# A change to a kernel

A Trainium2 kernel in Tile. Each change is traced through the code before it is run; then its result is given, and at the end why.

## The inputs

From the reference program:

~~~python
D_MODEL = 2048
BATCH = 1
SEQ = 512
DEPTH = 1
D_MIX = D_MODEL
D_RNN = D_MIX // 2
RNN_BLOCKS = 16
RNN_BLOCK = D_RNN // RNN_BLOCKS
CONV_WIDTH = 4
LRU_C = 8.0
MLA_HEADS = 8
QK_NOPE = 128
QK_ROPE = 64
V_HEAD = 128
D_ATT = MLA_HEADS * V_HEAD
Q_LORA = 512
KV_LORA = 512
ROPE_THETA = 10000.0
Q_BLOCK = 128
EPS = 1e-6
IN_SPLITS = (D_RNN, D_RNN, Q_LORA, KV_LORA, QK_ROPE, D_ATT)
D_IN = D_RNN + D_RNN + Q_LORA + KV_LORA + QK_ROPE + D_ATT
ADA_SCALE = 0.5
PLE_DIM = 256
A_HEADS = 16
A_KV_GROUPS = 4
A_REP = A_HEADS // A_KV_GROUPS
HEAD_DIM = 64
A_WIDTH = A_HEADS * HEAD_DIM
A_KV_WIDTH = A_KV_GROUPS * HEAD_DIM
CMP_LEN = 32
CMP_STRIDE = 16
CMP_RATIO = CMP_LEN // CMP_STRIDE
SEL_BLOCK = 64
SEL_TOP_N = 16
WINDOW = 512
FORCE_BONUS = 1000.0
B_WIDTH = D_MODEL // 2
B_GROUPS = 8
B_GROUP_DIM = B_WIDTH // B_GROUPS
B_CHUNK = 128
N_BRANCHES = 2
NEG = -1e30
IN_WIDTH = int(sum(IN_SPLITS_2))
SPLIT_IDX = [int(c) for c in np.cumsum(IN_SPLITS_2)[:-1]]
def setup_inputs(seed=0):
    out = dict(first_inputs(seed))
    for name, value in second_inputs(seed + 1).items():
        if name != "x":
            out[name + "_2"] = value
    return out
def setup_inputs(seed=0):
    import zlib
    import numpy as np
    out = dict(_drawn_inputs(seed))
    spreads = {}
    factors = {'b_ada': 5.397,
     'conv_b': 8.0,
     'b_rg_a': 64.0,
     'b_rg_x': 58.193,
     'q_a_norm': 8.0,
     'w_uq': 3.67,
     'kv_a_norm': 8.0,
     'q_norm_nope': 8.0,
     'q_norm_rope': 8.0,
     'k_norm_nope': 8.0,
     'k_norm_rope': 8.0,
     'norm_g_2': 2.845,
     'cmp_pe_k_2': 8.0,
     'cmp_w1_k_2': 4.585,
     'cmp_w2_k_2': 4.825,
     'cmp_pe_v_2': 28.473,
     'ln_v_g_2': 8.0,
     'ln_v_b_2': 32.836,
     'sgu_b_2': 6.259}
    for name, (base, spread) in spreads.items():
        noise = np.random.default_rng([zlib.crc32(name.encode()), seed]).standard_normal(out[name].shape)
        drawn = base * np.exp(spread * noise) if base else spread * noise
        out[name] = __import__('jax').numpy.asarray(drawn.astype(out[name].dtype))
    for name, factor in factors.items():
        out[name] = (out[name] * factor).astype(out[name].dtype)
    return out
~~~

## The kernel

This version passes the check below. Parts that the changes do not touch are left out, as marked.

~~~python
from contextlib import ExitStack
import numpy as np
import concourse.bass as bass
import concourse.tile as tile
from concourse import mybir
F32 = mybir.dt.float32
F32R = mybir.dt.float32r
I32 = mybir.dt.int32
AF = mybir.ActivationFunctionType
OP = mybir.AluOpType
AX = mybir.AxisListType
S = 512
D = 2048
TB = S // 128
KT = D // 128
EPS = 1e-6
# ... lines 17 to 27 left out
GATEN = 0
# ... lines 29 to 33 left out
def consts():
# ... lines 35 to 40 left out
    end = np.arange(32) * 16 + 31
    ok = (t >= end[None, None, :]) & (np.arange(32) < 31)
# ... lines 43 to 46 left out
    hi = ((slope.view(np.uint32) + np.uint32(0x800)) & np.uint32(0xFFFFF000)).view(np.float32)
    lo = slope - hi
# ... lines 49 to 52 left out
    for o, n, pos in ((512, 512, np.arange(S)), (1024, 128, np.tile(end, 4))):
# ... lines 54 to 56 left out
    r[0::2, 1152:1168] = hi
    r[1::2, 1152:1168] = lo
    return {"cst": c, "rws": r}
ROWS = (("b_ada", 48), ("conv_w", 32), ("conv_b", 8), ("b_rg_a", 8), ("b_rg_x", 8), ("lam", 8), ("qa", 4), ("kva", 4),
        ("qnn", 1), ("knn", 1), ("normg", 16), ("pe_k", 16), ("pe_v", 16))
WHERE = {}
NCOL = 0
for _n, _c in ROWS:
    WHERE[_n] = NCOL
    NCOL += _c
PARTS = {0: ((0, 2, 2), (2, 8, 1), (8, 16, 1)), 8: ((0, 2, 2), (2, 8, 1), (8, 16, 1)), 16: ((0, 4, 2), (4, 8, 2), (8, 16, 1))}
# ... lines 68 to 74 stand in the diff
    def cut(ks, c0, c1, n):
        return [(k0, k1, (c, c + n)) for c in range(c0, c1, n) for k0, k1 in ks]
    w_in = [(0, 2, (0, 256)), (0, 2, (1024, 1280))]
    w_in += [(2 * g, 2 * g + 2, (0, 256), (1024, 1280)) for g in range(1, 8)]
    w_in += [(k0, k1, (c0 + j * 128, c0 + (j + n) * 128))
             for m0, c0 in SEGS for k0, k1, n in PARTS[m0] for j in range(0, 8, n) if m0 + j not in EARLY]
# ... lines 81 to 88 stand in the diff
        "w_up_b_2": cut(rows(8, 8), 0, D, 128), "w_out_2": cut(rows(KT, 8), 0, D, 128),
        "w_ple_2": cut(rows(2, 2), 0, D, 512), "w_ple_gate_2": gate}
BLOCKS = blocks()
AT = {}
for _n, _bs in BLOCKS.items():
    _o = 0
    for _b in _bs:
        AT[_n, _b] = _o
        _o += (_b[1] - _b[0]) * 128 * sum(c1 - c0 for c0, c1 in _b[2:])
def pack(w, bs):
    w = w.reshape(-1, 128, w.shape[-1])
    return np.concatenate([np.concatenate([w[k0:k1, :, c0:c1] for c0, c1 in cs], 2).transpose(1, 0, 2).reshape(-1)
                           for k0, k1, *cs in bs])
def layout(inputs):
# ... lines 103 to 106 left out
    rows = np.concatenate([a.pop(names[n]).reshape(c, 128) for n, c in ROWS])
    a["cols"] = rows.T
    a["xT"] = a.pop("x")[0].T
    a["pT"] = a.pop("p_2")[0, 0].T
    a["pos"] = a.pop("positions")[0].reshape(TB, 128).T
# ... lines 112 to 115 left out
    w = a.pop("w_ada")[0].reshape(128, 16, 3, D)
# ... lines 117 to 120 left out
class Clock:
    def __init__(self):
        self.t = dict(PE=0.0, V=0.0, A=0.0, G=0.0, Q=0.0, pipe=0.0)
        self.ready = {}
        self.cold = 0.0
# ... lines 126 to 139 left out
    def dma(self, eng, out, in_):
        t = max(self.t[eng], self.ready.get(in_.tensor.name, 0.0))
        self.t[eng] = t + (0.6 if eng != "G" else 1.0)
        n = 4.0 * np.prod(out.shape)
        self.t["pipe"] = max(self.t["pipe"], t + 0.6) + n / 360e3
        self.ready[out.tensor.name] = self.t["pipe"] + 2.0
    def known(self, a):
        return self.ready.get(a.tensor.name, 0.0)
class Sides:
    def __init__(self, clock, width):
        self.clock, self.width = clock, width
        self.active, self.queue = [], []
    def enqueue(self, g):
        self.queue.append(g)
    def spawn(self, g, wide=False):
        self.active.append([g, wide, (), 0.0])
    def late(self, e):
        return max([self.clock.known(a) for a in e[2]], default=0.0)
    def advance(self, e):
        try:
            r = next(e[0]) or ()
# ... lines 161 to 165 left out
    def admit(self):
        wide = sum(1 for e in self.active if e[1])
        while self.queue and wide < self.width:
            self.spawn(self.queue.pop(0), True)
            wide += 1
    def pump(self):
        self.admit()
        t = self.clock.t
# ... lines 174 to 178 left out
                    break
                if e not in self.active or max(t["V"], t["A"]) > t["PE"] + BACKLOG:
                    break
                if self.late(e) > t["PE"] + SLACK + e[3]:
                    break
                self.advance(e)
    def until(self, done):
        while not done():
            self.advance(min(self.active, key=self.late))
    def drain(self):
        self.admit()
# ... lines 190 to 197 stand in the diff
    V, A, T, G, Q = nc.vector, nc.scalar, nc.tensor, nc.gpsimd, nc.sync
    cp = ctx.enter_context(tc.tile_pool(name="cp", bufs=1))
    mp = ctx.enter_context(tc.tile_pool(name="mp", bufs=28))
    sp = ctx.enter_context(tc.tile_pool(name="sp", bufs=NSLOT))
    wp = ctx.enter_context(tc.tile_pool(name="wp", bufs=NW))
    pp = ctx.enter_context(tc.tile_pool(name="pp", bufs=8, space=bass.MemoryType.PSUM))
    dp = ctx.enter_context(tc.tile_pool(name="dp", bufs=1, space=bass.MemoryType.DRAM))
    clock = Clock()
    def slot(shape, name, dt=F32):
        return sp.tile(shape, dt, name=name, tag="s", padded_shape=None)
    def wslot(shape, name, dt=F32):
        return wp.tile(shape, dt, name=name, tag="w")
    def bank(name="ps", shape=(128, 512)):
        return pp.tile(list(shape), F32, name=name, tag="p")
    def small(name, n=16):
        return mp.tile([128, n], F32, name=name, tag="m")
    def dram(name, shape=(128, 512)):
        return dp.tile(list(shape), F32, name=name, tag=name)
    def f(ap):
        return ap.bitcast(F32)
    def size(a):
        return float(np.prod(a.shape[1:]))
# ... lines 220 to 223 left out
    def tt(o, a, b, op):
        V.tensor_tensor(o, a, b, op=op)
        clock.note("V", 0.07 + size(o) * 1.04e-3, [o], [a, b])
    def gtt(o, a, b, op):
        G.tensor_tensor(o, a, b, op=op)
        clock.note("G", 0.16 + size(o) * 2.08e-3, [o], [a, b])
    def ts(o, a, s1, s2, op0, op1=None):
        if op1 is None:
            V.tensor_scalar(o, a, s1, None, op0=op0)
        else:
            V.tensor_scalar(o, a, s1, s2, op0=op0, op1=op1)
        clock.note("V", 0.07 + per_lane(s1, s2) + size(o) * (1.04e-3 if psum(a) else 0.52e-3), [o], [a, s1, s2])
    def vcopy(o, a):
        V.tensor_copy(o, a)
        clock.note("V", 0.07 + size(o) * (1.04e-3 if psum(a) else 0.52e-3), [o], [a])
    def stt(o, a, s, b, op0, op1, **k):
        V.scalar_tensor_tensor(o, a, s, b, op0=op0, op1=op1, **k)
        clock.note("V", 0.07 + per_lane(s) + size(o) * 1.04e-3, [o, *k.values()], [a, s, b])
    def reduce(o, a, op, **k):
        V.tensor_reduce(o, a, AX.X, op, **k)
        clock.note("V", 0.07 + size(a) * 1.04e-3, [o], [a])
    def recip(o, a):
        V.reciprocal(o, a)
        clock.note("V", 0.07 + size(o) * 8e-3, [o], [a])
    def act(o, a, fn=AF.Identity, **k):
        A.activation(o, a, fn, **k)
        n = sum(isinstance(x, bass.AP) for x in k.values())
        clock.note("A", (0.05 if psum(a) else 0.095) + 0.093 * n + size(a) * 0.835e-3,
                   [o] + ([k["accum_out"]] if "accum_out" in k else []), [a, *k.values()])
    def mm(o, l, r, start, stop_):
        T.matmul(o, l, r, start=start, stop=stop_)
        clock.note("PE", max(0.107, size(r) * (0.419e-3 if r.dtype == F32R else 1.67e-3)), [o], [l, r])
    def tr(o, a, i):
        T.transpose(o, a, i)
        clock.note("PE", 0.112, [o], [a])
    def dma(q, o, a):
        {"Q": Q, "A": A, "G": G}[q].dma_start(o, a)
        clock.dma(q, o, a)
    def split(src, hi, lo, scale=None):
        if scale is None:
            act(hi, src, AF.Copy)
            tt(lo, src, f(hi), OP.subtract)
        else:
            act(hi, src, AF.Identity, scale=scale)
            stt(lo, src, scale, f(hi), OP.mult, OP.subtract)
    def mm3(o, lh, ll, rh, rl, start=False, stop_=False):
        mm(o, lh, rh, start, False)
        mm(o, lh, rl, False, False)
        mm(o, ll, rh, False, stop_)
# ... lines 273 to 285 left out
        for _ in range(3):
# ... lines 287 to 320 left out
    sides = Sides(clock, WIDTH)
    spine = []
    def block(w, k0, k1, *cols):
        n = sum(c1 - c0 for c0, c1 in cols)
        o = AT[w, (k0, k1, *cols)]
        return I[w][o:o + 128 * (k1 - k0) * n].rearrange("(p k n) -> p k n", p=128, n=n)
    pTh, pTl = [], []
    stores = []
    ple_d = [[dram(f"ple{b}_{c}") for c in range(4)] for b in range(TB)]
# ... lines 330 to 352 left out
    def ple_unit(c):
        def mmf(hi, lo):
            for b in range(TB):
                ps = bank("pple")
                t = slice(b * 128, (b + 1) * 128)
                for kk in range(2):
                    mm3(ps, pTh[kk][:, t], pTl[kk][:, t], hi[:, kk, :], lo[:, kk, :], kk == 0, kk == 1)
                squares((XK + (KT,) * 16)[4 * c + b])
                o = slot([128, 512], "pleo")
                act(o, ps, AF.Copy)
                stores.append((ple_d[b][c], o))
                first_group(4 * c + b - RB)
                yield
# ... lines 366 to 374 left out
    def row_rsqrt(ssum, name, keep_cols=None, flag=None):
        ps = bank("pn" + name)
# ... lines 377 to 381 left out
        ms = small("ms" + name)
# ... lines 383 to 399 left out
    def x_stats():
        acc = [slot([128, 512], "xacc") for _ in range(2)]
# ... lines 402 to 436 left out
        ps = bank("pada")
# ... lines 438 to 440 left out
    def ada_group(g):
        acc = bank("pmod")
        a = slot([128, 512], "aacc")
        a3 = a.rearrange("p (s n) -> p s n", s=2)
        for k0 in range(0, 16, 4):
            ws = [(k, ada_raw.pop((g, k))) for k in range(k0, k0 + 4)]
# ... lines 447 to 471 left out
        ps = ada_sum(a, range(4))
# ... lines 473 to 500 left out
    def ada_gate():
        ws = {}
# ... lines 503 to 512 left out
        def sums(c, a):
# ... lines 514 to 536 left out
    def early_unit(g, js=(0, 1)):
        def mmf(hi, lo):
# ... lines 539 to 555 left out
    def part_unit(k0, k1, n, m0, c0):
        def mmf(hi, lo):
            for j in range(n):
                ps = bank("pp1")
                for k in range(k0, k1):
                    s = slice(j * 128, (j + 1) * 128)
                    mm3(ps, hi[:, k - k0, s], lo[:, k - k0, s], hh[k], hl[k], k == k0, k == k1 - 1)
                    yield
                m = m0 + j
                if k0 == 0:
                    acc1[m] = slot([128, 512], f"acc{m}")
                    act(acc1[m], ps, AF.Copy)
                else:
                    tt(acc1[m], ps, acc1[m], OP.add)
                yield
# ... lines 571 to 585 left out
    def rg_prep():
        for nm, w in (("a", I["w_rg_a"][0]), ("x", I["w_rg_x"][0])):
            for half in range(2):
                t = slot([128, 4, 128], f"bd{nm}{half}")
                V.memset(t, 0.0)
                for s in range(2):
                    src = w[half * 8:(half + 1) * 8].rearrange("(m s) i j -> s i m j", s=2)[s]
# ... lines 593 to 601 left out
        act(e, z, AF.Exp, scale=-1.0)
# ... lines 603 to 615 left out
    def rg(i, xr, gr):
# ... lines 617 to 627 left out
        xh, xl = slot([128, 512], "xch", F32R), slot([128, 512], "xcl", F32R)
# ... lines 629 to 637 left out
        act(la, pr, AF.Tanh, scale=0.5, bias=rgc[:, i:i + 1])
        act(ti, pi, AF.Tanh, scale=0.5, bias=rgc[:, 8 + i:9 + i])
# ... lines 640 to 644 left out
        act(e2, la, AF.Exp, scale=2.0)
        act(a, la, AF.Exp)
        yield
        act(la, la, AF.Tanh, scale=-1.0)
        tg = slot([128, 512], "tg")
        act(tg, gr, AF.Tanh, scale=0.5)
# ... lines 651 to 655 left out
        act(e2, e2, AF.Sqrt, scale=1.0 / 16)
# ... lines 657 to 668 left out
    kl0, kl1, _ = PARTS[0][-1]
    def last_unit(m, c0, after, pre=None):
        def mmf(hi, lo):
            ps = bank("pp1")
            for k in range(kl0, kl1):
                mm3(ps, hi[:, k - kl0, :], lo[:, k - kl0, :], hh[k], hl[k], k == kl0, k == kl1 - 1)
                yield
            a = acc1.pop(m)
            tt(a, ps, a, OP.add)
            after(a)
            yield
# ... lines 680 to 683 left out
        def fn(a):
            keep["xr", i] = a
        return fn
    def after_gr(i):
        def fn(a):
            rg_start(i, keep.pop(("xr", i)), a)
        return fn
    def after_ga(h):
        def fn(a):
            sides.spawn(ga_gen(h, a))
# ... lines 694 to 697 left out
        act(t, x, AF.Tanh, scale=0.5)
# ... lines 699 to 705 left out
    for n, c in enumerate(ORDER):
        pre = start_last if n == GATEN else None
# ... lines 708 to 712 left out
    def panel_units(w, cols, lh, ll, nk, kper, after, pre=None, whole=False):
# ... lines 714 to 717 left out
        def mk(u):
            def mmf(hi, lo):
                if u == 0:
                    st["ps"] = [bank("ppan") for _ in range(TB)]
                for b in range(TB):
                    t = slice(b * 128, (b + 1) * 128)
                    for kk in range(kper):
                        k = u * kper + kk
                        mm3(st["ps"][b][:, :n], lh[k][:, t], ll[k][:, t], hi[:, kk, :], lo[:, kk, :],
                            k == 0, k == nk - 1)
                        yield
                    if u == nk // kper - 1:
                        after(b, st["ps"][b])
                        yield
            return Unit(block(w, u * kper, (u + 1) * kper, *cols), (kper, n), mmf, pre=pre if u == 0 else None)
        return [mk(u) for u in range(nk // kper)]
    def whole_units(w, cols, lh, ll, nk, n, kper, after, pre):
        ws = {}
        nu = nk // kper
        def mk(u):
            def mmf(hi, lo):
                ws[u] = (hi, lo)
                if u < nu - 1:
                    return
                for b in range(TB):
                    ps = bank("ppan")[:, :n]
                    for k in range(nk):
                        h, l = ws[k // kper]
                        mm3(ps, lh[k][:, b * 128:(b + 1) * 128], ll[k][:, b * 128:(b + 1) * 128],
                            h[:, k % kper, :], l[:, k % kper, :], k == 0, k == nk - 1)
                        yield
                    after(b, ps)
                    yield
            return Unit(block(w, u * kper, (u + 1) * kper, *cols), (kper, n), mmf,
                        pre=pre if u == 0 else None, hold=nu if u == nu - 1 else 0, half=kper * n <= 512)
# ... lines 753 to 771 left out
    for kind, o, c0, n, kper in (("q", 0, 2048, 512, 2), ("k", 0, 2560, 256, 4), ("k", 256, 2816, 320, 2)):
# ... lines 773 to 776 left out
    def rope_tables():
# ... lines 778 to 780 left out
        for j, nm in enumerate(("q_norm_rope", "k_norm_rope")):
            src = I[nm]
            dma("G", rg_[:, j, :], bass.AP(tensor=src.tensor, offset=src.offset, ap=[[0, 128], [1, 64]]))
# ... lines 784 to 812 left out
    def rope(x, n, gain):
        o = slot([128, TB, n, 64], "ropeo")
        t = slot([128, 2, TB, n, 32], "ropet")
        x3 = x.rearrange("p b n d -> p (b n) d")
# ... lines 817 to 819 left out
        x1, x2 = x[:, :, :, 0:32], x[:, :, :, 32:64]
# ... lines 821 to 829 left out
    def mla_prep(kind):
        src, g = (qc, "qa") if kind == "q" else (kvc, "kva")
        ss = small("mss")
        junk = slot([128, 512], "junk2")
        yield [src[b] for b in range(TB)]
# ... lines 835 to 850 left out
        for kk in range(4):
# ... lines 852 to 866 left out
        ps = bank("pkr")
# ... lines 868 to 875 left out
    def attend(score, scale, gate, v, po, vd, first, last):
# ... lines 877 to 897 left out
        def expo(X, ps, sm):
            p = slot([128, 512], "P")
            for j, b, s in segs_(X, ps):
                act(p[:, s], ps[:, s], AF.Exp, bias=sm[:, 4 * j:4 * j + 1], scale=scale,
                    accum_out=sm[:, 4 * j + 1:4 * j + 2])
# ... lines 903 to 912 left out
        ps = [sc(XS[0]), sc(XS[1]), None]
# ... lines 914 to 921 left out
        ps[2] = sc(XS[2])
# ... lines 923 to 971 left out
        def fn(b, ps):
            if b == 0:
                qn[hp] = {("q", 0): slot([128, TB, 128], "qn"), ("q", 1): slot([128, TB, 128], "qn"),
                          "r": slot([128, TB, 2, 64], "qr")}
            t = qn[hp]
            p2 = ps[:, :384].rearrange("p (h c) -> p h c", h=2)
            act(t["q", 0][:, b, :], p2[:, 0, 0:128], AF.Copy)
            vcopy(t["q", 1][:, b, :], p2[:, 1, 0:128])
            act(t["r"][:, b], p2[:, :, 128:192], AF.Copy)
            if b == TB - 1:
                sides.spawn(mla_q(hp, t))
# ... lines 983 to 1018 left out
        ps = bank("pqT")
# ... lines 1020 to 1023 left out
        act(h, ps, AF.Identity, scale=col(g))
# ... lines 1025 to 1027 left out
    def mla_q(hp, t):
# ... lines 1029 to 1034 left out
        x3 = t["r"].rearrange("p b n d -> p (b n) d")
# ... lines 1036 to 1042 left out
        ps = bank("pqr")
# ... lines 1044 to 1109 left out
    def out_r(m):
        def pre():
# ... lines 1112 to 1115 left out
        def mmf(hi, lo):
            ps = bank("po1")
            for k in range(8):
                mm3(ps, hi[:, k, :], lo[:, k, :], yrh[k], yrl[k], k == 0, k == 7)
                yield
            x = blk.pop(m)
            stt(x, ps, modT[:, 32 + m:33 + m], x, OP.mult, OP.add)
            dma("G", x1p_d[m], x)
            yield
# ... lines 1125 to 1130 left out
    def out_a(m):
        def pre():
            if m == 0:
                sides.drain()
# ... lines 1135 to 1138 left out
        def mmf(hi, lo):
            ps = bank("po1")
            for k in range(8):
                mm3(ps, hi[:, k, :], lo[:, k, :], yah[k], yal[k], k == 0, k == 7)
                yield
            x1 = blk.pop(("p", m))
            stt(x1, ps, modT[:, 32 + m:33 + m], x1, OP.mult, OP.add)
            dma("G", x1_d[m], x1)
            h2h[m], h2l[m] = slot([128, 512], f"h2h{m}", F32R), slot([128, 512], f"h2l{m}", F32R)
            split(x1, h2h[m], h2l[m], cols[:, WHERE["normg"] + m:WHERE["normg"] + m + 1])
            sides.spawn(sq_gen(m, x1))
            yield
        return Unit(block("w_out", 8, 16, (m * 128, (m + 1) * 128)), (8, 128), mmf, pre=pre)
    def sq_gen(m, x1):
        if m == 0:
            act(sqa["acc"], x1, AF.Square)
        else:
            sq = slot([128, 512], "sq1")
            act(sq, x1, AF.Square)
            yield [sq]
            tt(sqa["acc"], sqa["acc"], sq, OP.add)
        if m == KT - 1:
            yield [sqa["acc"]]
            yield from row_rsqrt(sqa["acc"], "2", rs2)
        yield
    rs2 = cp.tile([128, TB], F32, name="rs2")
    def need(kind):
        return lambda: sides.until(lambda: cT[kind][1][3] is not None)
    fill = [out_r(m) for m in range(KT)]
    nf = 0
    for hp, n in enumerate(FILL):
        spine += fill[nf:nf + n]
        nf += n
        if hp < 4:
            spine += panel_units("w_uq", ((hp * 384, hp * 384 + 384),), *cT["q"], 4, 2, after_q(hp), need("q"), True)
            spine += panel_units("w_ukv", ((hp * 512, hp * 512 + 512),), *cT["k"], 4, 2, after_kv(hp), need("k"), True)
    spine += [out_a(m) for m in range(KT)]
    w2 = "w_in_2"
    def bcast(src, n, off=0):
        return bass.AP(tensor=src.tensor, offset=src.offset + off, ap=[[0, 128], [1, n]])
    def ch_units(w, c0, n, after, pre=None, kt=KT, rhs=None):
        st = {}
        rh, rl = rhs or (h2h, h2l)
        def mk(u):
            def mmf(hi, lo):
                if u == 0:
                    st["ps"] = bank("pch")
                ps = st["ps"][:n]
                for kk in range(8):
                    k = u * 8 + kk
                    mm3(ps, hi[:, kk, :], lo[:, kk, :], rh[k], rl[k], k == 0, k == kt - 1)
                    yield
                if u == kt // 8 - 1:
                    after(ps)
                    yield
            return Unit(block(w, u * 8, u * 8 + 8, (c0, c0 + n)), (8, n), mmf, pre=pre if u == 0 else None)
        return [mk(u) for u in range(kt // 8)]
    def normed(ps, name, n=128, scale=None):
        x = slot([n, 512], name)
        if scale is None:
            tt(x, ps, R_["2"][:n], OP.mult)
        else:
            stt(x, ps, scale, R_["2"][:n], OP.mult, OP.mult)
        return x
    vx = {}
    sv_d = [dram(f"sv{i}") for i in range(8)]
    ob_d = [dram(f"ob{i}") for i in range(8)]
# ... lines 1206 to 1212 stand in the diff
        act(q, x, AF.Square)
        yield [q]
        ts(q, q, 0.044715, 1.0, OP.mult, OP.add)
        tt(q, q, x, OP.mult)
        yield [q]
        act(q, q, AF.Tanh, scale=c1)
        yield [q]
        stt(x, q, 1.0, x, OP.add, OP.mult, **k)
    def after_v(i):
        def fn(b, ps):
            if i == 0 and b == 0:
                vx["sum"] = small("lnsum")
                vx["left"] = 2 * TB
            o = 0
            for c0, c1 in VGL[i]:
                if c0 < 4656:
                    ts(gates[:, b, :], ps[:, o:o + c1 - c0], rs2[:, b:b + 1], 0.5, OP.mult, OP.mult)
                    if b == TB - 1:
                        sides.spawn(gl_gen())
                    continue
                while c0 < c1:
                    c, j = divmod(c0 - 4656, 512)
                    n = min(512 - j, c1 - c0)
                    if j == 0:
                        vx[b, c] = slot([128, 512], "vx")
                    act(vx[b, c][:, j:j + n], ps[:, o:o + n], AF.Identity, scale=rs2[:, b:b + 1])
                    o, c0 = o + n, c0 + n
                    if j + n == 512:
                        sides.spawn(v_gelu(b, c))
        return fn
    gates = cp.tile([128, TB, 48], F32, name="gates")
    def gl_gen():
        g2 = gates.rearrange("p b c -> p (b c)")
        yield [g2]
        act(g2, g2, AF.Tanh)
        yield [g2]
        ts(g2, g2, 0.5, 0.5, OP.mult, OP.add)
    def v_gelu(b, c):
        sm = vx["sum"]
        yield from gelu2_gen(vx[b, c], accum_out=sm[:, 2 * b + c:2 * b + c + 1])
        vx["left"] -= 1
        if not vx["left"]:
            sides.spawn(sgu())
# ... lines 1256 to 1258 left out
    def sgu_load():
        for half in range(2):
            w = vx["w", half] = slot([128, 4, 128], "sguw")
            dma("G", w, I["sgu_w_2"][0, half * 4:(half + 1) * 4].rearrange("g t s -> t g s"))
            sides.spawn(sgu_mask(w))
            for nm, src in (("g", "ln_v_g_2"), ("b", "ln_v_b_2")):
                t = vx[nm, half] = slot([128, 512], "ln")
                dma("G", t, bcast(I[src], 512, half * 512))
            t = vx["s", half] = slot([128, 4, 128], "sgub")
            dma("G", t, bcast(I["sgu_b_2"], 512, half * 512).rearrange("p (g t) -> p g t", g=4))
    def sgu():
        sm = vx["sum"]
        mu = small("lnmu")
        tt(mu[:, 0:4], sm[:, 0:8:2], sm[:, 1:8:2], OP.add)
        ts(mu[:, 0:4], mu[:, 0:4], -1.0 / 1024, None, OP.mult)
        yield
        for b in range(TB):
            for c in range(2):
                ts(vx[b, c], vx[b, c], mu[:, b:b + 1], None, OP.add)
# ... lines 1278 to 1298 left out
        for half in range(2):
# ... lines 1300 to 1304 left out
            ws = [slot([128, 2, 2, 128], "wT", F32R) for _ in range(2)]
# ... lines 1306 to 1340 left out
        for t, src in ((rowt, I["rws"][:, 0:512]), (rsc, I["rws"][:, 1152:1168]), (k, I["rws"][:, 512:1024]),
                       (c, I["rws"][:, 1024:1152])):
# ... lines 1343 to 1353 left out
        def fn(ps):
            kc_[kind, t] = normed(ps, "cT")
            if t == 1:
                sides.spawn(compress(kind))
        return fn
    def compress(kind):
# ... lines 1360 to 1366 left out
        for half in range(2):
# ... lines 1368 to 1373 left out
        for g in range(4):
            e = slot([128, 264], "E")
            V.memset(e[:, 256:264], 0.0)
            src = kc_[kind, g // 2][(g % 2) * 64:(g % 2 + 1) * 64]
# ... lines 1378 to 1386 left out
        for q in range(4):
            w = slot([128, 4, 128], "w1s", F32R)
            src = w1r[q // 2][:, (q % 2) * 4:(q % 2) * 4 + 4, :]
# ... lines 1390 to 1420 left out
        act(th, hs, AF.Tanh, scale=0.5)
# ... lines 1422 to 1449 left out
    for kind, c0 in (("k", 1024), ("v", 1280)):
# ... lines 1451 to 1455 left out
        def fn(ps):
            sides.spawn(k_gen(gp, br, normed(ps, "kT")))
# ... lines 1458 to 1472 left out
        for n, rows, src in (("zA", 128, cmp_t["kA"]), ("zB", 128, cmp_t["kB"])):
# ... lines 1474 to 1480 left out
        def fn(ps):
            sides.spawn(v_gen(gp, br, normed(ps, "vT")))
# ... lines 1483 to 1485 left out
        ps = bank("pvT")
# ... lines 1487 to 1498 left out
        def fn(ps):
            qT[t] = normed(ps, "qT", scale=0.125)
        return fn
    def after_za(t):
        def fn(ps):
            zA[t] = normed(ps, "za")
            sides.spawn(silu2_gen(zA[t]))
        return fn
    def start_heads(gp):
        def fn():
            if gp:
                sides.drain()
            while len(vS) < 2 * gp + 2 or len(kA) < 4 * gp + 4 or "v" not in cmp_t or "kA" not in cmp_t:
                sides.advance(min(sides.active, key=sides.late))
            put_kB(gp)
            heads = {h: nsa_head(h) for h in range(8 * gp, 8 * gp + 8)}
            groups_ = {g: nsa_group(g) for g in (2 * gp, 2 * gp + 1)}
            a, b = groups_
            for x in (groups_[a], heads[4 * a], heads[4 * a + 1], groups_[b], *(heads[h] for h in range(4 * a + 2, 4 * a + 8))):
                sides.enqueue(x)
# ... lines 1519 to 1535 left out
        ps = bank("pcs")
# ... lines 1537 to 1545 left out
        ps = bank("pcS")
# ... lines 1547 to 1636 left out
        def fn(ps):
            uzt[i] = normed(ps, "u")
            sides.spawn(gelu2_gen(uzt[i]))
            sv = slot([128, 512], "svl")
            dma("G", sv, sv_d[i])
            uzt["sv", i] = sv
        return fn
    def after_zb(i):
        def fn(ps):
            sides.spawn(ob_gen(i, normed(ps, "zb")))
# ... lines 1647 to 1657 left out
        def fn(ps):
            sides.spawn(mg_gen(m, normed(ps, "mg")))
        return fn
    def mg_gen(m, x):
        yield [x]
        act(x, x, AF.Tanh, scale=0.5)
        dma("G", sg_d[m], x)
        done["sg"].append(m)
    spine += gp_units(0)
    for i in range(8):
        spine += ch_units(w2, 3632 + i * 128, 128, after_u(i), start_heads(0) if i == 0 else None)
        spine += ch_units(w2, 5680 + i * 128, 128, after_zb(i))
    spine += gp_units(1)
    def load_up_late():
        sides.spawn(load_up())
    for m in range(32):
        spine += ch_units(w2, 6704 + m * 128, 128, after_mg(m), {0: start_heads(1), UPM: load_up_late}.get(m))
    oah, oal, obh, obl = ([None] * 8 for _ in range(4))
    mgh, mgl = [None] * KT, [None] * KT
    sg = {}
    def load_up():
        raw = {}
        lst = [(ob_d, obh, obl, i) for i in range(8)] + [(oa_d, oah, oal, i) for i in range(8)]
        def load(n):
            if n < len(lst):
                raw[n] = slot([128, 512], "oin")
                dma("G", raw[n], lst[n][0][lst[n][3]])
        while len(done["ob"]) < 8:
# ... lines 1686 to 1688 left out
        for n, (_, oh, ol, i) in enumerate(lst):
            while n + 3 < 16 and n + 3 >= 8 and lst[n + 3][3] not in done["oa"]:
                yield
            x = raw.pop(n)
# ... lines 1693 to 1696 left out
            tt(l, x, f(h), OP.subtract)
            oh[i], ol[i] = h, l
            load(n + 3)
    order = [(j, m) for n in range(KT + UPB) for j, m in ((1, n), (0, n - UPB)) if 0 <= m < KT]
    def load_sg(n):
        if n < len(order):
            j, m = order[n]
            sides.until(lambda: 16 * j + m in done["sg"])
            sg[j, m] = slot([128, 512], "sgl")
            dma("G", sg[j, m], sg_d[16 * j + m])
    def up_pre(n):
        def fn():
            if n == 0:
                load_sg(0)
                load_sg(1)
            load_sg(n + 2)
            j, m = order[n]
            if m == 0:
                ls = obl if j else oal
                sides.until(lambda: all(x is not None for x in ls))
        return fn
    def after_up(j, m):
        def fn(ps):
            t = sg[j, m]
            stt(t, t, 1.0, ps, OP.add, OP.mult)
            if j == 0:
                tt(t, t, sg.pop((1, m)), OP.add)
                mgh[m], mgl[m] = slot([128, 512], f"mgh{m}", F32R), slot([128, 512], f"mgl{m}", F32R)
                split(sg.pop((0, m)), mgh[m], mgl[m], 0.5)
        return fn
# ... lines 1727 to 1752 stand in the diff
        ps = bank("px2")
        for b in range(TB):
            tr(ps[:, b * 128:(b + 1) * 128], x[:, b * 128:(b + 1) * 128], ident)
        o = slot([128, TB, 128], "x2o")
# ... lines 1757 to 1827 stand in the diff
        ts(y.bitcast(I32), y.bitcast(I32), -1.0, float(0x5F3759DF), OP.mult, OP.add)
        ts(h, x, -0.5, None, OP.mult)
        for _ in range(3):
# ... lines 1831 to 1839 stand in the diff
    def fetch(upto):
        while issued["dma"] < len(spine):
            u = spine[issued["dma"]]
            if issued["dma"] >= upto + (8 if u.half else 0) or not u.half and issued["live"] >= NW:
                return
            u.raw = space(u)([128, *u.shape], "wraw")
            dma("Q", u.raw, u.src)
            issued["dma"] += 1
            issued["live"] += not u.half
    def split_next():
        u = spine[issued["split"]]
        u.hi, u.lo = space(u)([128, *u.shape], "whi", F32R), space(u)([128, *u.shape], "wlo", F32R)
# ... lines 1852 to 1857 stand in the diff
        issued["split"] += 1
        issued["live"] += not u.half
    def ahead(force, more=True):
        i = issued["i"]
        while force and issued["split"] <= i and issued["split"] < len(spine):
            fetch(issued["split"] + 1)
            split_next()
        if not more:
            return
        fetch(i + LD)
        while issued["split"] < issued["dma"]:
            u = spine[issued["split"]]
            t = clock.t
            if hh[0] is None and issued["split"] > 3 or (issued["split"] >= i + LS + (8 if u.half else 0) or not u.half and issued["live"] >= NW or
                    clock.known(u.raw) > t["PE"] + AHEAD or max(t["V"], t["A"]) > t["PE"] + LATE):
                break
            split_next()
    def begin():
        ple_prep()
        ada_spread()
        fetch(2)
        x_load(0, XF)
        fetch(4)
        x_load(XF, KT)
        ada_dma(16)
        fetch(6)
        sides.spawn(x_stats())
        ada["x"] = sides.active[-1]
        sides.spawn(ada_all())
        ada["gen"] = sides.active[-1]
# ... lines 1888 to 1898 stand in the diff
                sides.pump()
        issued["live"] -= 0 if u.half else 2 * u.hold
        u.hi = u.lo = None
    sides.drain()
    prev = None
    for ins in list(nc.cur_bb.bb.instructions):
        if prev is not None:
            tc.add_manual_dep(ins, prev.name, mybir.DependencyInfo(
                mybir.DependencyClass.NoSync, mybir.DependencyReason.SCHED_ONLY), reason="order")
        prev = ins
def build(nc, arrays):
    I = {}
    for name, a in arrays.items():
        I[name] = nc.dram_tensor(f"in_{name}_dram", a.shape, mybir.dt.from_np(a.dtype), kind="ExternalInput").ap()
    out = nc.dram_tensor("out_0_dram", (1, S, D), F32, kind="ExternalOutput").ap()
    with tile.TileContext(nc) as tc, ExitStack() as ctx:
        emit(ctx, tc, I, out)
def kernel(**inputs):
    import concourse.bacc as bacc
    from concourse.bass_utils import run_bass_kernel_spmd
# ... lines 1919 to 1923 left out
~~~

## The check

Each version is built for the chip and then run in the instruction-level simulator with its race detector on. The run must end, and the outputs must be finite and agree with the reference within bounds. A version can fail by a data race, a semaphore race, a deadlock, NaN or inf, wrong values, a read of memory that it has not written, or a refusal by the build. The simulator fills memory that was never written with NaN and refuses most reads of bytes that still belong to an earlier tile. Tile gives a tile its slot at its first write; tiles of one tag take their slots in the order in which the code first writes them, while other ready work may be reordered; a deadlock over slots is found when the kernel is built. The race detector takes semaphore waits and drains, with what follows from them, as order. Queue order serves between TensorE's matmuls and transposes, except in the row-tile case below; on another engine it does not order a compute instruction's write after an earlier compute instruction's read, whatever the distance. It also counts as data races, when nothing orders them, two engines on one PSUM bank and 32-partition quadrant, reads included; two matmuls from different row tiles of one tiling mode into one bank and quadrant; and two Pool instructions in which different Q7 cores both read or both write the same 16 partitions, the cores being counted from each operand's start partition. A wait on an engine's compute instruction covers its earlier compute instructions. Most reads of SBUF or PSUM bytes last written under another tensor's name are refused, padding included.

## Change 1, to the kernel above

~~~diff
--- before.py
+++ after.py
@@ -68,7 +68,8 @@
 SEGS = ((0, 0), (8, 1024), (16, 3136))
 EARLY = (0, 1, 8, 9)
 VGL = (((4656, 5016),), ((5016, 5376),), ((5376, 5680), (2560, 2608)))
-GATES = ((0, 512), (512, 512), (1024, 512), (1536, 256), (1792, 256))
+THIN = True
+SUMS = 150
 def blocks():
     def rows(nk, kper):
         return [(k, k + kper) for k in range(0, nk, kper)]
@@ -81,8 +82,7 @@
     w_in += cut(rows(KT, 2), 2048, 2560, 512) + cut(rows(KT, 4), 2560, 2816, 256) + cut(rows(KT, 2), 2816, 3136, 320)
     w_in2 = [b for c0, c1 in ((0, 2560), (2608, 4656), (5680, 10800)) for b in cut(rows(KT, 8), c0, c1, 128)]
     w_in2 += [(k0, k1, *cs) for cs in VGL for k0, k1 in rows(KT, 2)]
-    gate = [b for i, (c0, n) in enumerate(GATES)
-            for b in cut(rows(KT, (512 if i == len(GATES) - 1 else 1024) // n), c0, c0 + n, n)]
+    gate = cut(rows(KT, 2), 0, D, 512)
     return {
         "w_in": w_in, "w_uq": cut(rows(4, 2), 0, 1536, 384), "w_ukv": cut(rows(4, 2), 0, 2048, 512),
         "w_out": cut(rows(KT, 8), 0, D, 128), "w_in_2": w_in2, "w_up_a_2": cut(rows(8, 8), 0, D, 128),
@@ -190,8 +190,9 @@
         while self.active:
             self.advance(min(self.active, key=self.late))
 class Unit:
-    def __init__(self, src, shape, mm, pre=None, hold=1, half=False):
+    def __init__(self, src, shape, mm, pre=None, hold=1, half=False, thin=False):
         self.src, self.shape, self.mm, self.pre, self.hold, self.half = src, shape, mm, pre, hold, half
+        self.thin = thin
         self.raw = self.hi = self.lo = None
 def emit(ctx, tc, I, out):
     nc = tc.nc
@@ -1206,7 +1207,7 @@
     oa_d = [dram(f"oa{i}") for i in range(8)]
     sg_d = [dram(f"sg{i}") for i in range(32)]
     c1 = 0.7978845608028654
-    done = {"oa": [], "ob": [], "sg": []}
+    done = {"oa": [], "ob": [], "sg": [], "x2": 0}
     def gelu2_gen(x, **k):
         q = slot(list(x.shape), "gq")
         yield [x]
@@ -1727,26 +1728,28 @@
     for n, (j, m) in enumerate(order):
         spine += ch_units("w_up_b_2" if j else "w_up_a_2", m * 128, 128, after_up(j, m), up_pre(n), 8,
                           (obh, obl) if j else (oah, oal))
-    x2h, x2l = [None] * KT, [None] * KT
     x2_d = dram("x2t", (128, TB, D))
+    x2r, F = {}, {}
+    O2 = [m for k in range(8) for m in (k, k + 8)]
     xl = {}
-    def load_x1(m):
-        if m < KT:
+    def load_x1(n):
+        if n < KT:
+            m = O2[n]
             xl[m] = slot([128, 512], "x1l")
             dma("G", xl[m], x1_d[m])
-    def out2_pre(m):
+    def out2_pre(n):
         def fn():
-            if m == 0:
+            if n == 0:
                 load_x1(0)
-            load_x1(m + 1)
+            load_x1(n + 1)
         return fn
     def after_o2(m):
         def fn(ps):
-            x = xl.pop(m)
+            x = x2r[m] = xl.pop(m)
             tt(x, ps, x, OP.add)
-            x2h[m], x2l[m] = slot([128, 512], f"x2h{m}", F32R), slot([128, 512], f"x2l{m}", F32R)
-            split(x, x2h[m], x2l[m])
             sides.spawn(x2_gen(m, x))
+            if m >= 8:
+                sides.spawn(early_forms(m - 8))
         return fn
     def x2_gen(m, x):
         yield [x]
@@ -1757,71 +1760,227 @@
         yield [ps]
         act(o, ps.rearrange("p (b n) -> p b n", b=TB), AF.Copy)
         dma("G", x2_d[:, :, m * 128:(m + 1) * 128], o)
-    for m in range(KT):
-        spine += ch_units("w_out_2", m * 128, 128, after_o2(m), out2_pre(m), KT, (mgh, mgl))
-    ssq = cp.tile([128, TB, 8], F32, name="ssq")
-    x3 = {}
-    pl_ = {}
-    def gate_load(i):
-        if i >= len(GATES):
-            return
-        c0, n = GATES[i]
-        for b in range(TB):
-            if c0 % 512 == 0:
-                x3[b, c0 // 512] = slot([128, 512], "x3")
-            p = slot([128, n], "plel")
-            dma("G", p, ple_d[b][c0 // 512][:, c0 % 512:c0 % 512 + n])
-            dma("G", x3[b, c0 // 512][:, c0 % 512:c0 % 512 + n], x2_d[:, b, c0:c0 + n])
-            pl_[i, b] = p
-    def gate_pre(i):
+        done["x2"] += 1
+    def quarters(k):
+        a, c = x2r[k], x2r[k + 8]
+        return a[:, 0:256], c[:, 0:256], a[:, 256:512], c[:, 256:512]
+    def form(q, k, x):
+        t = slot([128, 2, 256], "F" + q, F32R)
+        act(t[:, 0], x, AF.Copy)
+        yield [t]
+        tt(t[:, 1], x, f(t[:, 0]), OP.subtract)
+        F[q, k] = t
+    def early_forms(k):
+        x11, _, x21, x22 = quarters(k)
+        yield [x22]
+        yield from form("1", k, x11)
+        s = slot([128, 2, 256], "fs")
+        tt(s[:, 0], x11, x21, OP.subtract)
+        tt(s[:, 1], s[:, 0], x22, OP.add)
+        yield [s]
+        yield from form("7", k, s[:, 0])
+        yield from form("6", k, s[:, 1])
+    def late_forms():
+        for k in range(8):
+            yield
+            yield from form("2", k, quarters(k)[1])
+        for k in range(8):
+            x11, x12, x21, x22 = quarters(k)
+            yield
+            s = slot([128, 2, 256], "fs")
+            tt(s[:, 0], x21, x22, OP.subtract)
+            yield [s]
+            yield from form("5", k, s[:, 0])
+            tt(s[:, 1], x12, x11, OP.subtract)
+            tt(s[:, 1], s[:, 1], s[:, 0], OP.add)
+            yield [s]
+            yield from form("3", k, s[:, 1])
+            x2r.pop(k)
+        for k in range(8):
+            yield
+            yield from form("4", k, x2r[k + 8][:, 256:512])
+            x2r.pop(k + 8)
+    for n, m in enumerate(O2):
+        spine += ch_units("w_out_2", m * 128, 128, after_o2(m), out2_pre(n), KT, (mgh, mgl))
+    PROD = ("1", "7", "6", "2", "5", "3", "4")
+    PAIRS = (0, 1)
+    ws_d = {(p, n, u): dram(f"ws{p}{n}{u}", (128, 1024)) for p in PAIRS for n in ("x1", "x2", "x3", "y1") for u in range(4)}
+    def wblock(p, i, j, u):
+        k, c = 8 * i + 2 * u, (2 * p + j) * 512
+        return block("w_ple_gate_2", k, k + 2, (c, c + 512))
+    def wsums():
+        for p in PAIRS:
+            for step in range(8):
+                for u in range(4):
+                    d = {n: ws_d[p, n, u].rearrange("p (k n) -> p k n", k=2) for n in ("x1", "x2", "x3", "y1")}
+                    o, a = ((d["x1"], wblock(p, 0, 0, u)), (d["y1"], wblock(p, 1, 1, u)), (d["x1"], wblock(p, 0, 1, u)),
+                            (d["y1"], wblock(p, 0, 1, u)), (d["x2"], d["x1"]), (d["x2"], wblock(p, 1, 1, u)),
+                            (d["x3"], d["x2"]), (d["x3"], wblock(p, 1, 0, u)))[step]
+                    if step in (2, 3, 5, 7):
+                        G.dma_start(o, a, accum_op=OP.add, max_dma_last_dim=4096)
+                        clock.dma("G", o, a)
+                    else:
+                        dma("G", o, a)
+                    yield
+    def wsrc(p, q, u):
+        if q in "123":
+            return wblock(p, *{"1": (0, 0), "2": (1, 0), "3": (1, 1)}[q], u)
+        return ws_d[p, {"7": "y1", "6": "x2", "5": "x1", "4": "x3"}[q], u].rearrange("p (k n) -> p k n", k=2)
+    ssq = cp.tile([128, TB, 4], F32, name="ssq")
+    x3, pl_, acc, tmp, part = {}, {}, {}, {}, {}
+    def gate_load(b, c):
+        x3[b, c] = slot([128, 512], "x3")
+        pl_[b, c] = slot([128, 512], "plel")
+        dma("G", pl_[b, c], ple_d[b][c])
+        dma("G", x3[b, c], x2_d[:, b, c * 512:(c + 1) * 512])
+    def gated(b, c, src, s=slice(0, 512), end=False):
+        x = x3[b, c][:, s]
+        t = slot([128, 512], "tgate")[:, s]
+        act(t, src, AF.Tanh, scale=0.5)
+        stt(t, t, 1.0, pl_[b, c][:, s], OP.add, OP.mult)
+        stt(x, t, 0.5, x, OP.mult, OP.add)
+        o = ssq[:, b, c:c + 1]
+        if end:
+            o = small("sqe")[:, 0:1]
+            stt(t, x, 1.0, x, OP.mult, OP.mult, accum_out=o)
+        else:
+            act(t, x, AF.Square, accum_out=o)
+        return o
+    def scaled(b, c):
+        x = x3[b, c]
+        tt(x, x, pl_["fg", c], OP.mult)
+    def after_prod(p, q, j):
+        c = 2 * p
+        ps = acc[q, j] if q == "7" else acc.pop((q, j))
+        if q == "1":
+            t = tmp["1", j] = slot([128, 512], "q1")
+            act(t, ps, AF.Copy)
+        elif q == "6":
+            w = tmp["w", j] = slot([128, 512], "wq")
+            tt(w, ps, tmp["1", j], OP.subtract)
+        elif q == "2":
+            t = tmp.pop(("1", j))
+            tt(t, ps, t, OP.add)
+            gated(j, c, t)
+        elif q == "5":
+            e, t, w, p7 = slot([128, 512], "eq"), slot([128, 512], "c22"), tmp["w", j], acc.pop(("7", j))
+            tmp["e", j] = e
+            tt(e, ps, w, OP.add)
+            tt(t, e, p7, OP.subtract)
+            tt(w, p7, w, OP.subtract)
+            gated(2 + j, c + 1, t)
+        elif q == "3":
+            t = tmp.pop(("e", j))
+            tt(t, ps, t, OP.add)
+            gated(j, c + 1, t)
+        elif q == "4":
+            t = tmp.pop(("w", j))
+            tt(t, ps, t, OP.add)
+            gated(2 + j, c, t)
+        if p == 1:
+            if q in "253":
+                b, cc_ = {"2": (j, c), "5": (2 + j, c + 1), "3": (j, c + 1)}[q]
+                scaled(b, cc_)
+            if q == "3":
+                sides.spawn(finish(j, ()))
+            if q == "5":
+                sides.spawn(part_gen(2 + j))
+    OUT = {"2": (0, 0), "5": (2, 1), "3": (0, 1), "4": (2, 0)}
+    def prod_pre(p, q, u):
         def fn():
-            if i == 0:
-                sides.drain()
+            if p == 0:
+                sides.until(lambda: (q, 2 * u + 1) in F)
+            if u:
+                return
+            if p == 0 and q == "1":
+                for _ in sums_:
+                    pass
+                sides.spawn(late_forms())
+            if p == 1 and q == "1":
                 for c in range(4):
-                    t = slot([128, 512], "fg")
+                    t = pl_["fg", c] = slot([128, 512], "fg")
                     dma("G", t, bcast(I["final_g_2"], 512, c * 512))
-                    pl_["fg", c] = t
-            gate_load(i)
+            if p == 1 and q in "762":
+                for b, c in {"7": ((0, 0), (1, 0)), "6": ((2, 1), (3, 1), (0, 1)), "2": ((1, 1), (2, 0), (3, 0))}[q]:
+                    scaled(b, c)
+            if q in OUT:
+                sides.until(lambda: done["x2"] == KT)
+                b, c = OUT[q]
+                for j in range(2):
+                    gate_load(b + j, 2 * p + c)
         return fn
-    last = len(GATES) - 1
-    part = {}
-    def after_gate(i):
-        def fn(b, ps):
-            c0, n = GATES[i]
-            t = slot([128, n], "tgate")
-            act(t, ps[:, :n], AF.Tanh, scale=0.5)
-            x = x3[b, c0 // 512][:, c0 % 512:c0 % 512 + n]
-            fg = pl_["fg", c0 // 512][:, c0 % 512:c0 % 512 + n]
-            stt(t, t, 1.0, pl_[i, b], OP.add, OP.mult)
-            stt(x, t, 0.5, x, OP.mult, OP.add)
-            if i < last:
-                act(t, x, AF.Square, accum_out=ssq[:, b, i:i + 1])
-                tt(x, x, fg, OP.mult)
-                if i == last - 1:
-                    sides.spawn(part_gen(b))
-                return
-            stt(t, x, 1.0, x, OP.mult, OP.mult, accum_out=ssq[:, b, i:i + 1])
-            sides.spawn(finish(b, x, fg))
-        return fn
+    def prod_units(p, q):
+        last_ = p == 1 and q == "4"
+        held = {}
+        def mk(u):
+            def mmf(hi, lo):
+                if last_:
+                    held[u] = (hi, lo)
+                    if u == 3:
+                        yield from last_product(held)
+                    return
+                for j in range(2):
+                    if u == 0:
+                        acc[q, j] = bank("pg" + q)
+                    ps = acc[q, j]
+                    t = slice(j * 128, (j + 1) * 128)
+                    for kk in range(2):
+                        w = F[q, 2 * u + kk]
+                        mm3(ps, w[:, 0, t], w[:, 1, t], hi[:, kk, :], lo[:, kk, :], u == 0 and kk == 0,
+                            u == 3 and kk == 1)
+                        yield
+                    if u == 3:
+                        after_prod(p, q, j)
+                        yield
+                if p == 1:
+                    for kk in range(2):
+                        F.pop((q, 2 * u + kk))
+            return Unit(wsrc(p, q, u), (2, 512), mmf, pre=prod_pre(p, q, u),
+                        hold=(4 if u == 3 else 0) if last_ else 1, thin=THIN and p == 0 and u % 2 == 1)
+        return [mk(u) for u in range(4)]
+    def last_product(ws):
+        for j in range(2):
+            t = slice(j * 128, (j + 1) * 128)
+            sums = []
+            for s in (slice(0, 512),) if j == 0 else (slice(0, 256), slice(256, 512)):
+                ps = bank("pg4")[:, s]
+                for k in range(8):
+                    hi, lo = ws[k // 2]
+                    w = F["4", k]
+                    mm3(ps, w[:, 0, t], w[:, 1, t], hi[:, k % 2, s], lo[:, k % 2, s], k == 0, k == 7)
+                    yield
+                x = tmp["w", j][:, s]
+                tt(x, ps, x, OP.add)
+                sums.append(gated(2 + j, 2, x, s, s.stop == 512))
+            sides.spawn(finish(2 + j, sums))
+            yield
     def part_gen(b):
         yield [ssq]
         p = part[b] = small("part")
-        reduce(p[:, 0:1], ssq[:, b, :last], OP.add)
+        tt(p[:, 0:1], ssq[:, b, 0:1], ssq[:, b, 1:2], OP.add)
+        tt(p[:, 0:1], p[:, 0:1], ssq[:, b, 3:4], OP.add)
         ts(p[:, 0:1], p[:, 0:1], 1.0 / D, EPS, OP.mult, OP.add)
-    def finish(b, x, fg):
+    def finish(b, sums):
         yield
-        ms = part[b]
-        stt(ms[:, 0:1], ssq[:, b, last:last + 1], 1.0 / D, ms[:, 0:1], OP.mult, OP.add)
+        if sums:
+            ms = part[b]
+            for o in sums:
+                stt(ms[:, 0:1], o, 1.0 / D, ms[:, 0:1], OP.mult, OP.add)
+        else:
+            ms = part[b] = small("part")
+            reduce(ms[:, 0:1], ssq[:, b, :], OP.add)
+            ts(ms[:, 0:1], ms[:, 0:1], 1.0 / D, EPS, OP.mult, OP.add)
         r = rsqrt1(ms)
         yield
-        stt(x, x, r, fg, OP.mult, OP.mult)
-        for c in range(4):
-            y = x3[b, c] if c < 3 else x3[b, c][:, :GATES[last][0] - 1536]
-            if c < 2:
+        for n, c in enumerate((2, 3, 1, 0)):
+            y = x3[b, c]
+            if sums and c == 2:
+                stt(y, y, r, pl_["fg", c], OP.mult, OP.mult)
+            elif n < 3:
                 act(y, y, AF.Identity, scale=r)
             else:
                 ts(y, y, r, None, OP.mult)
-            dma("QAQG"[c], out[0, b * 128:(b + 1) * 128, c * 512:(c + 1) * 512], x3[b, c])
+            dma("QAQG"[n], out[0, b * 128:(b + 1) * 128, c * 512:(c + 1) * 512], y)
     def rsqrt1(ms):
         x, h, y, t = (ms[:, j:j + 1] for j in range(4))
         ts(y.bitcast(I32), x.bitcast(I32), 1, None, OP.logical_shift_right)
@@ -1831,9 +1990,9 @@
             stt(t, y, h, y, OP.mult, OP.mult)
             stt(y, t, 1.5, y, OP.add, OP.mult)
         return y
-    for i, (c0, n) in enumerate(GATES):
-        spine += panel_units("w_ple_gate_2", ((c0, c0 + n),), x2h, x2l, KT, (512 if i == last else 1024) // n, after_gate(i),
-                             gate_pre(i), i == last)
+    for p in PAIRS:
+        for q in PROD:
+            spine += prod_units(p, q)
     issued = {"dma": 0, "split": 0, "live": 0, "i": 0}
     def space(u):
         return slot if u.half else wslot
@@ -1852,6 +2011,11 @@
         if issued["split"] in GSPLIT:
             act(u.hi, u.raw, AF.Copy)
             gtt(u.lo, u.raw, f(u.hi), OP.subtract)
+        elif u.thin:
+            act(u.hi, u.raw, AF.Copy)
+            act(u.lo, f(u.hi), AF.Copy, scale=-1.0)
+            G.dma_start(u.lo, u.raw, accum_op=OP.add, max_dma_last_dim=4096)
+            clock.dma("G", u.lo, u.raw)
         else:
             split(u.raw, u.hi, u.lo)
         u.raw = None
@@ -1888,11 +2052,14 @@
         split_next()
         split_next()
     begin()
+    sums_ = wsums()
     for i, u in enumerate(spine):
         issued["i"] = i
         if u.pre:
             u.pre()
         ahead(True)
+        if i >= SUMS and i % 2 == 0:
+            next(sums_, None)
         for _ in u.mm(u.hi, u.lo):
             ahead(False)
             if i > 1:
~~~

### Trace

1. The hunks in order.
- `GATES` goes; `THIN = True` and `SUMS = 150` arrive.
- `w_ple_gate_2` is packed as blocks (k, k+2) × 512 columns.
- `Unit` gains `thin`.
- `done` gains the counter `"x2"`.
- `w_out_2` stage: order `O2`; `x2h/x2l` and their split go; `x2r` keeps fp32 tiles; `early_forms` is spawned for m ≥ 8.
- Large hunk: forms `F` ([128,2,256] F32R, tag "s"), DRAM tiles `ws_d` built by GpSimd DMAs, seven products per pair (PSUM tag "p"), `ssq` [128,4,4], new `finish`.
- The spine takes `prod_units`.
- `split_next` gains a thin branch: two activations and an accumulating DMA.
- The main loop steps `sums_` from unit 150.

2. Packing. `wblock(p,i,j,u)` asks for k = 8i+2u, c = (2p+j)·512. First (0,2,(0,512)), last (14,16,(1536,2048)); both are keys of `cut(rows(KT,2),0,D,512)`. The lookup closes.

3. Weight sums, with Wij = `wblock(p,i,j,u)`. Steps 0 to 7 give x1 = W00+W01, y1 = W11+W01, x2 = x1+W11, x3 = x2+W10. Each accumulating step follows a plain write of the same DRAM pool tile: step 0 before 2, 1 before 3, 4 before 5, 6 before 7. Source and destination are both F32. Queue order would not order these DMAs; the order comes from Tile's dependencies on the `dp.tile` tiles, as for `x1_d`.

4. Can a `ws_d` read be emitted before its writes? `fetch` runs up to `i + LD` ahead, and `LD` is left out. Unit count before the products, from the printed lines: `out_r` 16, `out_a` 16, MLA 16, u/zb 32, mg 64, up 32, `w_out_2` 32, so 208, plus `w_in`, the `gp_units` and others, which are partly left out. The 64 steps at even i from 150 end at i = 276. `w_in` has 9 + 3 segments × about 20 + 20 blocks, and the remaining `w_in_2` columns add over 50 units, so products start past 330. In addition `for _ in sums_` empties the generator in the pre of (0,"1",0), four units before the first `ws_d` reader "7". The suspicion closes on the count.

5. Algebra. A11 = x11 (tokens 0–255, k<8), A12 = x12, A21, A22. Products: P1 = A11W00, P7 = (A11−A21)(W11+W01), P6 = (A11−A21+A22)(W00+W01+W11), P2 = A12W10, P5 = (A21−A22)(W00+W01), P3 = (A12−A11+A21−A22)W11, P4 = A22(W00+W01+W11+W10).
- `gated(j,c)`: P1+P2 = A11W00+A12W10, correct.
- w = P6−P1; e = P5+w. With S = A11−A21+A22: e = (A21−A22+S)(W00+W01)+S·W11−A11W00 = A11W01+S·W11.
- `gated(j,c+1)`: e+P3 = A11W01+(S+A12−S)W11 = A11W01+A12W11, correct.
- `gated(2+j,c+1)`: e−P7 = A11W01+S·W11−(A11−A21)(W11+W01) = A21W01+A22W11, correct.
- w' = P7−w = (A11−A21)(W01+W11)−S(W00+W01+W11)+A11W00 = −A22(W01+W11)+(A21−A22)W00.
- `gated(2+j,c)`: w'+P4 = A21W00+A22W10, correct.
All four quadrants match.

6. PSUM. `acc["7",j]` stays until "5": two held banks plus two current, plus the banks of the last `x2_gen`, within `bufs=8`. Every `tt` has at most one PSUM input: `tt(t, e, p7)` and `tt(w, p7, w)` one each. Each group starts with `u == 0 and kk == 0` in its own bank. In `last_product` the two halves for j=1 each take a fresh `bank("pg4")`. No bank carries two open groups.

7. Writers before readers. `F[q,2u+1]` is awaited by `sides.until` for p=0; is `F[q,2u]` there too? `late_forms` is sequential in k. `early_forms(k)` are separate generators, so 2u could lag 2u+1; a lag would be a Python lookup error at build. `min(..., key=late)` favours the earlier-ready generator, and the body of `pump` is partly left out. `gate_load` waits on `done["x2"] == KT`, counted after the `x2_d` store is emitted. `late_forms` pops `x2r[k]` in loop 2 and reads only `x2r[k+8]` in loop 3.

8. `fg` scaling, once per tile. Pre of p=1: (0,0),(1,0),(2,1),(3,1),(0,1),(1,1),(2,0),(3,0), all eight p=0 tiles. `after_prod`: (j,2),(2+j,3),(j,3). The tiles (2+j,2) get `fg` in `finish` through `sums and c == 2`. Sixteen tiles, none twice.

9. `ssq`. For b=0,1 columns 0,1 come in p=0, column 2 at "2", column 3 at "3" before `finish(j, ())` reduces all four. For b=2,3 `part_gen` reads columns 0,1,3, all written by "5" of p=1. Column 2 arrives through `sums`: j=0 one `sqe`; j=1 `ssq[:,3,2]` (first half, `end` false) and one `sqe`. `ssq[:,2,2]` is never written and never read. `part[b]` is spawned eight units before `finish` needs it.

10. Slot pressure. Peak on tag "s": 56 forms, up to 16 `x3`, 4 `fg`, `tmp` and `plel` tiles, near 85. Each form is 2·256·4 = 2 KiB, the existing slot size. `NSLOT` and `NW` are left out, so no total can be formed. `hold=4` needs 8 "w" slots at once; the `live` count returns 2·4 at u=3, matching four units. A slot deadlock is possible but does not follow from printed lines.

11. The thin branch. It runs for p=0 and u = 1, 3, so 14 units, since `THIN` is true, unless the index is in `GSPLIT`, whose values are left out. Arithmetic: lo = −hi, then lo += raw, equal to raw − hi. Operands: `u.lo` is `F32R` in SBUF, `u.raw` is F32 in SBUF. The Trainium skill, "DMA: Bandwidth & Descriptors", states that accumulate and cast both belong to GpSimd-issued DMAs, and that a float32r destination always casts. `G.dma_start` is therefore the permitted queue for each feature. This DMA combines both: it reads back a float32r destination and adds. Whether cast with accumulate is allowed in one DMA, the Trainium skill does not say. The read of `u.lo` follows the ScalarE write and precedes the matmul through tile dependencies; `u.raw` is released after the DMA as its last accessor.

12. Precision of that branch. −hi is exact; the sum is rounded on the cast to float32r like the VectorE path. The Winograd sums enlarge the operands by a small factor, while three-term `mm3` keeps near-fp32 accuracy, and the result feeds a tanh gate.

13. Weighing. Algebra, indices, `ssq` coverage, scaling and PSUM groups close on printed lines. No fault is certain. The open risks, in order of meeting: a build refusal of the accumulating DMA into the F32R `u.lo` (or of the DRAM-to-DRAM accumulate), then a slot deadlock on tag "s" or "w" under unseen `NSLOT` and `NW`. Neither follows from what is printed. The riskiest new access that can be settled is the read of `x2_d` in `gate_load`, closed by `sides.until(lambda: done["x2"] == KT)`. The forecast is a pass, with refusal by the build as the nearest alternative.

Verdict before the run: it passes the check (chance of passing: 57 in 100).

### Result

The version passed the check. It also gave the right result on a Trainium2 chip.

## Why change 1 passed

A near version read memory that it had not written, or went out of bounds:

~~~text
RuntimeError: Attempt to read data for sbuf tensor F5_19743 (id: 2931) accessed memory that's potentially conflicting with
  - x1l_18039 (line 208, 
~~~

From that version to this one:

~~~diff
--- before.py
+++ after.py
@@ -1766,8 +1766,9 @@
         return a[:, 0:256], c[:, 0:256], a[:, 256:512], c[:, 256:512]
     def form(q, k, x):
-        t = F[q, k] = slot([128, 2, 256], "F" + q, F32R)
+        t = slot([128, 2, 256], "F" + q, F32R)
         act(t[:, 0], x, AF.Copy)
         yield [t]
         tt(t[:, 1], x, f(t[:, 0]), OP.subtract)
+        F[q, k] = t
     def early_forms(k):
         x11, _, x21, x22 = quarters(k)
~~~

The most fragile place is the hand-over of the form tiles. `prod_pre` gates the products of the first pair on `sides.until(lambda: (q, 2 * u + 1) in F)`, so an entry in `F` must mean that both halves are emitted. `form` writes `t[:, 0]` with `act`, yields, then writes `t[:, 1]` with `tt`. The last line, `F[q, k] = t`, registers the tile only after that second write.

The near version registered it at `t = F[q, k] = slot(...)`. `until` could then stop at `yield [t]`, and `mm3` could emit its read of `w[:, 1, t]` before `tt` was emitted. Tile orders by emitted access history, so that read has no writer to wait for. The message fits: it names a read of `F5_19743` that conflicts with `x1l_18039`, likely the earlier holder of that slot under tag "s". The reading instruction is not printed; the matmul on the low half is likely.

The deciding rule comes from the code (emission order through `F`) and the check: most reads of bytes last written under another tensor's name are refused. On a chip such a read would likely take stale data as the low part; not run.

The trace in hindsight. Steps 5, 8 and 9 carried the forecast; algebra, scaling and `ssq` coverage recount correctly. Step 7 examined the wait on `F` but asked only whether `F[q,2u]` exists, missing that `F[q, k] = t` follows both writes.

Step 4 is false at "four units before the first `ws_d` reader": `ws_d` is also read inside `wsums`, and `fetch` issues the load of "7" ahead of its unit; the unit count closes it. Its "about 20" blocks for each segment is also false: the printed `SEGS`, `PARTS` and `EARLY` give 15, 15 and 16, so 46 and not about 60. The blocks printed in `blocks()` still add up to more than 330 ahead of the products. Step 10's peak "near 85" is false as well: it adds 56 forms to 16 `x3` tiles, but `gate_load` first asks for an `x3` of the second pair in the pre of "2", after the 24 forms of "1", "7" and "6" have had their last read. Steps 10 and 11 rested on left-out `NSLOT`, `NW`, `GSPLIT`.

The result settles both open doubts: no slot deadlock, and, unless the left-out `GSPLIT` takes every thin unit, the accumulating DMA into the F32R `u.lo` builds and gave right results on the chip.

To carry over. When generators emit a tile's writes across a `yield` and a consumer waits on a dictionary entry or counter, check that the entry is set after the last write is emitted, not at allocation.
